# A change to a kernel

A Trainium2 kernel in raw Bass. Each change is traced through the code before it is run; then its result is given, and at the end why.

## The inputs

From the reference program:

~~~python
D_MODEL = 1024
BATCH = 1
SEQ = 512
DEPTH = 2
GRID_W = 64
CTX_LEN = 256
EPS = 1e-6
N_MIXERS = 3
POOL_SLOT, ATTN_SLOT, SGU_SLOT = 0, 1, 2
N_POOL_LAYERS = len(range(POOL_SLOT, DEPTH, N_MIXERS))
N_ATTN_LAYERS = len(range(ATTN_SLOT, DEPTH, N_MIXERS))
N_SGU_LAYERS = len(range(SGU_SLOT, DEPTH, N_MIXERS))
CTX_LAST_READER = max([i for i in range(DEPTH) if i % N_MIXERS == ATTN_SLOT], default=-1)
POOL_WINDOWS = (2, 4, 8, 16)
POOL_GROUPS = len(POOL_WINDOWS)
POOL_CH = D_MODEL // POOL_GROUPS
HEAD_DIM = 64
N_Q_HEADS = D_MODEL // HEAD_DIM
N_KV_HEADS = 4
Q_PER_KV = N_Q_HEADS // N_KV_HEADS
Q_DIM = N_Q_HEADS * HEAD_DIM
KV_DIM = N_KV_HEADS * HEAD_DIM
QKV_DIM = Q_DIM + 2 * KV_DIM
ROPE_THETA = 10000.0
ROPE_AXIS_DIM = HEAD_DIM // 2
Q_BLOCK = 128
CHUNK = 128
SGU_WIDTH = D_MODEL
SGU_CH = 128
SGU_GROUPS = SGU_WIDTH // SGU_CH
N_EXPERT_GROUPS = 4
EXPERTS_PER_GROUP = 4
N_EXPERTS = N_EXPERT_GROUPS * EXPERTS_PER_GROUP
TOPK_IN_GROUP = 2
D_EXPERT = 256
def setup_inputs(seed=0):
    out = dict(first_inputs(seed))
    for name, value in second_inputs(seed + 1).items():
        if name != "x":
            out[name + "_2"] = value
    return out
def setup_inputs(seed=0):
    import zlib
    import numpy as np
    out = dict(_drawn_inputs(seed))
    spreads = {}
    factors = {'norm1_g': 4.539,
     'pool_ls': 3.415,
     'attn_qg': 8.0,
     'attn_kg': 8.0,
     'moe_brg': 20.754,
     'moe_bre': 37.401,
     'norm2_g': 6.733,
     'pool_b': 3.188,
     'ffn_conv_b_2': 20.933,
     'norm_gains_2': 4.614}
    for name, (base, spread) in spreads.items():
        noise = np.random.default_rng([zlib.crc32(name.encode()), seed]).standard_normal(out[name].shape)
        drawn = base * np.exp(spread * noise) if base else spread * noise
        out[name] = __import__('jax').numpy.asarray(drawn.astype(out[name].dtype))
    for name, factor in factors.items():
        out[name] = (out[name] * factor).astype(out[name].dtype)
    return out
~~~

## The kernel

This version passes the check below. Parts that the changes do not touch are left out, as marked.

~~~python
import numpy as np
import concourse.bass as bass
from concourse import mybir
F32 = mybir.dt.float32
F32R = mybir.dt.float32r
BF16 = mybir.dt.bfloat16
I32 = mybir.dt.int32
U32 = mybir.dt.uint32
ALU = mybir.AluOpType
ACT = mybir.ActivationFunctionType
AX = mybir.AxisListType
NOV = (11, 7)
EPS = 1e-6
NEG = -1e30
BIG = 4096.0
CELL = 2048
CELLS = 9
# ... lines 18 to 20 left out
    at = 0
# ... lines 22 to 33 left out
    def wait_ge(self, s, value):
        if value > self.passed.get(s.num, 0):
            self.e.wait_ge(s, value)
            self.passed[s.num] = value
class Ring:
    def __init__(self, nc, view):
        self.full = [nc.alloc_semaphore(f"ring_full{i}") for i in range(CELLS)]
        self.n, self.over = [0] * CELLS, [None] * CELLS
        self.cells, self.at, self.view, self.of = CELLS, 0, view, {}
    def restart(self, cells, at=0):
        self.cells, self.at = cells, at
    def place(self, key, src, n, over):
        k = -(-n // CELL)
        at = self.at + -self.at % k
        if at % self.cells + k > self.cells:
            at += self.cells - at % self.cells
        c = at % self.cells
        self.at = at + k
        before = [self.over[i] for i in range(c, c + k) if self.over[i] is not None]
        for i in range(c, c + k):
            self.over[i] = over
        self.n[c] += 16
        self.of[key] = (c, n, src, self.full[c], self.n[c], before)
    def ap(self, key):
        c, n = self.of[key][:2]
        return self.view[:, c * CELL:c * CELL + n]
# ... lines 60 to 64 left out
def build(nc, A):
    T, V, S, G, Y = nc.tensor, nc.vector, nc.scalar, nc.gpsimd, nc.sync
    pe, dve, act, pool, sp = Engine(T), Engine(V), Engine(S), Engine(G), Engine(Y)
    sem = nc.alloc_semaphore
    where, top = {}, [16512]
    def place(name, shape, dt, offset=None):
        if offset is None:
            n = 2 if dt == BF16 else 4
            for k in shape[1:]:
                n *= k
            offset, top[0] = top[0], top[0] + n + -n % 32
            assert top[0] <= 229344, (name, top[0])
        where[name] = offset
        return nc.alloc_sbuf_tensor_at(name, shape, dt, offset=offset)
# ... lines 79 to 81 left out
    XL = place("XL", [128, 8, 512], F32)
    XH = sb("XH", 8448)
    XC, HB = XH[:, 0:2048].rearrange("p (c n) -> p c n", n=256), XH[:, 2048:8448]
    cells = sb("ring", CELL * CELLS)
    mod = place("mod", [128, 2, 48, 2], F32)
# ... lines 87 to 96 left out
    slots = place("slots", [128, 16, 2], I32)
# ... lines 98 to 107 left out
    PB = place("PB", [128, 2, 6, 128], BF16, where["work"] + 14336 * 4)
    INFO = place("INFO", [128, 6, 16, 12], BF16, where["work"] + 15104 * 4)
    SEL = place("SEL", [128, 6, 12], BF16, where["work"] + 15680 * 4)
    PS = nc.alloc_psum_tensor("PS", [128, 8, 512], F32)
    def C(name):
        return cst[:, CST[name][0]:CST[name][0] + CST[name][1]]
# ... lines 114 to 126 left out
    def W(off, *shape):
        return view(work, off, *shape)
    def mm(out, l, r, start, stop):
        return T.matmul(out, l, r, start=start, stop=stop, skip_group_check=True)
# ... lines 131 to 134 left out
    ident = C("ident")
# ... lines 136 to 139 left out
    sq_act, sq_dve, st_add, st_sqrt, st_rcp, st_bc = [sem("stat_" + n) for n in ("sq_act", "sq_dve", "added", "sqrt", "rcp", "spread")]
    md_a, md_b = sem("mod_scaled"), sem("mod_shifted")
    pw_win, pl_mm, pl_y, pl_x = [sem("pool_" + n) for n in ("window", "product", "y", "x")]
    rt_lg, rt_lt, rt_tr, rt_exp, rt_m, rt_rk, rt_blk = [sem("route_" + n) for n in ("logits", "biased", "turned", "exp", "chosen", "rank", "blocks")]
    th_tr, th_c, ht_out = sem("token_turned"), sem("token_copied"), sem("token_stored")
    in_p, in_mm, in_i = [sem("slot_" + n) for n in ("onehot", "info", "index")]
    xg = [sem(f"rows_landed{i}") for i in range(3)]
    mo_turn, mo_xa, mo_xd, mo_sg, mo_hd, mo_ht, mo_hc, mo_dn, mo_ya, mo_yd = [sem("moe_" + n) for n in (
# ... lines 148 to 154 stand in the diff
    sx_h, sx_l = sem("qk_hi"), sem("qk_lo")
    sm_s, sm_b, sm_m, sm_e, sm_r, sm_x, sm_y, sm_n, sm_t, sm_ta, sm_td, sm_pv = [sem("soft_" + n) for n in (
# ... lines 157 to 159 left out
    w_hi, w_lo, w_done = sem("weight_hi"), sem("weight_lo"), sem("weight_products")
# ... lines 161 to 163 left out
    an_t, an_xp, an_xd = sem("add_scaled"), sem("add_pool"), sem("add_dve")
    sk_q, sk_k, sk_z, sk_aa, sk_ad, sk_e, sk_ln, sk_s, sk_h, sk_l, sk_c, sk_t, sk_v = [sem("stick_" + n) for n in (
        "q", "k", "z", "abs_act", "abs_dve", "exp", "log", "sum", "hi", "lo", "cumulated", "a", "values")]
    dq, dk, dz = sem("dil_q"), sem("dil_k"), [sem(f"dil_bias{i}") for i in range(3)]
    fu_r, fu_a, fu_d, fu_s, fu_f, fx_h, fx_l, fd_ca = [sem("ffn_" + n) for n in ("scaled", "tap2", "taps", "silu", "f", "f_hi", "f_lo", "copied_act")]
    po_half, fd_mm, own = sem("out_first_half"), sem("ffn_down_chunk"), sem("dve_step")
# ... lines 170 to 179 stand in the diff
                if call == 3 or CALLS[call][2] and c % 2:
                    nd += 1
                    SQ[call, c] = (sq_dve, nd)
                else:
# ... lines 184 to 189 stand in the diff
    UNIT, STREAM, part_of = [], {}, {}
    def experts(layer, shift):
        name, first = f"exp{layer}", len(UNIT)
# ... lines 193 to 207 stand in the diff
        ring.place(("wq", n), A["wq"][n], 4096, (at_p, 4 * n + 8))
    ring.restart(4)
    for n in range(16, 24):
        ring.place(("wmod", n), A["wmod"][1, n - 12], 4096, (ad_rows, 4 * n - 44))
    def stream(name, units, places, early, later=None, order=None, over=()):
        first = len(UNIT)
        STREAM[name] = (first, places, early, later or early, order or range(places), over or (0,) * places)
        for key, src, n, cut, many in units:
# ... lines 216 to 219 left out
        L = 1024 // kc
        return lambda key, i: ring.cut(key, kc, n)[:, :, i * L:(i + 1) * L]
    def by_rows(kc, n):
        L = 1024 // n
# ... lines 224 to 228 left out
    stream("wo", [(("wo", n), A["wo"][n], 4096, by_columns(8, 512), 4) for n in range(2)], 5, 3, 5)
# ... lines 230 to 235 stand in the diff
           [(("sbo", n), A["sbo"][n], 4096, by_columns(8, 512), 4) for n in range(2)], 3, 3)
# ... lines 237 to 242 left out
        name, key, cut, i = UNIT[p]
        first, places, early, later, order, over = STREAM[name]
        before = first - over[p - first] if p - first < places else p - places + 1
# ... lines 246 to 249 left out
        src = cut(key, i)
        hi, lo = [RS[:, order[(p - first) % places], x, :].rearrange("p (a n) -> p a n", a=src.shape[1]) for x in range(2)]
        return key, src, hi, lo, before
    def ahead(name, i, late=True):
        first, places, early, later, order, over = STREAM[name]
        return min(part_of[name].stop, first + i + (later if late else early))
    def landed(key):
        return ring.of[key][3:5]
    htok, lt, hT = W(0, 6, 1024), W(6144, 2, 128), [W(6400 + i * 256, 2, 128) for i in range(2)]
    yb = [W(i * 1024, 1024) for i in range(2)]
    xs = [W(9216 + i * 1024, 1024) for i in range(3)]
# ... lines 261 to 267 stand in the diff
    HL = HB[:, 0:4096].rearrange("p (c n) -> p c n", n=512)
    PH = HB[:, :].rearrange("p (c n) -> p c n", n=800)
# ... lines 270 to 281 left out
    oh, tb, rel = HB[:, 0:2304], HB[:, 2304:4608], HB[:, 4608:4632]
# ... lines 283 to 287 left out
        return PS[:, 2 * h:2 * h + 2, :].rearrange("p a n -> p (a n)")[:, 0:768]
# ... lines 289 to 295 stand in the diff
    def hs(k, cols=slice(0, 512)):
# ... lines 297 to 332 left out
    def pe_program():
# ... lines 334 to 347 left out
        def stat_add(call, c):
            s, n, both = CALLS[call]
            i = SEQ[call, c] % 4
            pe.wait_ge(*SQ[call, c])
            for j in range(n // 128):
                x = mm(PS[32 * j:32 * j + 32, s, 0:128], C("mean"), sq[:, i, j * 128:(j + 1) * 128], c == 0, c == 7)
            x.then_inc(st_add, 1)
        def stat_spread(call):
            s, n, both = CALLS[call]
            pe.wait_ge(st_rcp, call + 1)
            for j in range(n // 128):
                x = mm(PS[:, 2 + s, j * 128:(j + 1) * 128], C("sel")[0:n // 4, j * 128:(j + 1) * 128],
                       rs[0:n // 4, s, :], True, True)
            x.then_inc(st_bc, 1)
        def stat(*calls):
            for c in range(8):
                for call in calls:
                    stat_add(call, c)
            for call in calls:
                stat_spread(call)
# ... lines 368 to 438 left out
        def info(layer, nt, e):
# ... lines 440 to 446 stand in the diff
            for hf in range(2):
# ... lines 448 to 454 left out
        def moe(layer, nt):
# ... lines 456 to 504 left out
            for i in range(NOV[layer]):
                before = dict(pe.passed)
                with T.If(r > i):
                    pe.wait_ge(d_sem, 5 * i + 1)
                    for t in range(nt):
                        x = mm(PS[:, 5, 0:12], PB[:, 0, t, :], SEL[:, t, :], t == 0, t == nt - 1)
                    x.then_inc(p_sem, 1)
# ... lines 512 to 518 stand in the diff
                    up_products(2, xT, w.rearrange("p (k n) -> p k n", n=512)).then_inc(p_sem, 1)
                    pe.wait_ge(d_sem, 5 * i + 4)
                    pe.wait_ge(mo_hc, at + 16)
# ... lines 522 to 524 left out
                    pe.wait_ge(mo_ya, at + 16)
                    pe.wait_ge(mo_yd, at + 16)
                    for hf in range(2):
                        for k in range(2):
# ... lines 529 to 563 stand in the diff
                w = ring.cut(key, 8, 512)
# ... lines 565 to 571 stand in the diff
                n = (512, 256)[ITEMS[j][2]]
                pe.wait_ge(md_a, 48)
# ... lines 574 to 576 left out
            def turned(j):
                if ITEMS[j][3]:
                    pe.wait_ge(at_n, j + 1)
                    pe.wait_ge(at_s, TURNED.index(j) - 1)
                    mm(PS[:, 4 + j % 2, :], C("rot"), a_kn[j % 2], True, True).then_inc(at_r, 1)
            def v_rows(i):
                t = V_ORDER[i]
# ... lines 584 to 590 stand in the diff
# ... lines 591 to 713 left out
        def project_rows(first, b0, i, call=None, turns=((),) * 8):
# ... lines 715 to 745 left out
        def project_out(first, kc, src_of, base, po, call, banks, made=0):
# ... lines 747 to 753 left out
            stat_add(call, 7)
            stat_spread(call)
# ... lines 756 to 762 stand in the diff
# ... lines 763 to 960 left out
        stat_spread(2)
        stat_spread(3)
# ... lines 963 to 973 stand in the diff
        ffn(1)
    def act_program():
        made = {name: part_of[name].start for name in STREAM}
        def copy(out, x, **kw):
            return S.activation(out, x, ACT.Copy, **kw)
# ... lines 979 to 990 left out
        def square(call, c, x, ready, value):
            act.wait_ge(st_add, SEQ[call, c] - 3)
            act.wait_ge(ready, value)
            S.activation(sq[:, SEQ[call, c] % 4, 0:x.shape[-1]], x, ACT.Square).then_inc(sq_act, 1)
        def table(s):
            S.activation(tiny[:, s:s + 1], C("eps"), ACT.Sqrt)
        def root(call):
# ... lines 998 to 1014 stand in the diff
# ... lines 1015 to 1048 left out
        def moe(layer, nt):
# ... lines 1050 to 1085 left out
            for i in range(NOV[layer]):
                before = dict(act.passed)
                with S.If(r > i):
                    act.wait_ge(p_sem, 5 * i + 2)
                    copy(xT[:, 0:4, :].rearrange("p a n -> p (a n)"), PS[:, 0, :]).then_inc(a_sem, 1)
                    act.wait_ge(p_sem, 5 * i + 3)
                    S.activation(sg[0], PS[:, 2, 0:256], ACT.Silu).then_inc(a_sem, 1)
                    act.wait_ge(p_sem, 5 * i + 4)
                    copy(hT[0].rearrange("p a n -> p (a n)"), PS[:, 4, 0:256]).then_inc(a_sem, 1)
                    act.wait_ge(p_sem, 5 * i + 5)
                    act.wait_ge(ys[0], 16 * (8 * layer + 8))
                    act.wait_ge(y_sem, 16 * i)
                    act.wait_ge(d_sem, 5 * i + 2)
                    copy(yb[0][:, 0:512], PS[:, 6, :], scale=gates[:, 15, 2:3]).then_inc(a_sem, 1)
                act.passed = before
# ... lines 1101 to 1117 stand in the diff
                act.wait_ge(at_b, j - 1)
# ... lines 1119 to 1124 left out
            def v_rows(i):
                act.wait_ge(at_v, i + 1)
                copy(Vt[:, V_ORDER[i], :], PS[:, 7, 0:256]).then_inc(at_vc, 1)
            def split_qk(i):
                what, n = QK[i]
                act.wait_ge(at_o, 10)
# ... lines 1131 to 1137 stand in the diff
                else:
# ... lines 1139 to 1188 left out
        def sums_copied(p, b, rl, at):
            act.wait_ge(sm_x, at + p + 1)
            act.wait_ge(sm_n, at + p)
            copy(rl, PS[:, b, :]).then_inc(sm_y, 1)
        def hi_parts(i, name, late):
# ... lines 1194 to 1200 stand in the diff
                if n == 4:
                    split_hi(name, late[0])
# ... lines 1203 to 1369 left out
        for call in (0, 1):
# ... lines 1371 to 1378 left out
        root(2)
# ... lines 1380 to 1391 stand in the diff
        stick()
# ... lines 1393 to 1401 left out
    def dve_program():
# ... lines 1403 to 1407 left out
        def step(i):
            stepped(i)
            dve.wait_ge(own, steps[0])
        def split_lo(name, upto):
            while made[name] < upto:
                p = made[name]
                key, src, hi, lo, before = parts(p)
                dve.wait_ge(w_hi, p + 1)
                V.tensor_tensor(lo, src, hi.bitcast(F32), ALU.subtract).then_inc(w_lo, 1)
                made[name] += 1
# ... lines 1418 to 1435 left out
        def square(call, c, x, ready, value):
            dve.wait_ge(st_add, SEQ[call, c] - 3)
            dve.wait_ge(ready, value)
            V.tensor_tensor(sq[:, SEQ[call, c] % 4, 0:x.shape[-1]], x, x, ALU.mult).then_inc(sq_dve, 1)
# ... lines 1440 to 1443 left out
            V.reciprocal(r, r).then_inc(st_rcp, 1)
# ... lines 1445 to 1451 stand in the diff
                    V.scalar_tensor_tensor(out=out(c, s), in0=X[:, c, :], scalar=aff[:, layer, k, c, s:s + 1],
                                           in1=PS[:, 2 + s, 0:n], op0=ALU.mult, op1=ALU.mult).then_inc(md_a, 1)
# ... lines 1454 to 1502 left out
        def route(layer, nt):
# ... lines 1504 to 1509 left out
            def new(*shape):
                n = 1
                for s in shape:
                    n *= s
                at[0] += n
                assert at[0] <= 8448
                return W(at[0] - n, *shape)
            def bc(x, axis, shape):
                return x.unsqueeze(axis).to_broadcast([128, *shape])
            def first_max(x, val, onehot, mx):
                step(V.tensor_reduce(val, x, AX.X, ALU.max))
                step(V.tensor_tensor(onehot, x, bc(val, 2, (nt, 4)), ALU.is_equal))
                step(V.tensor_tensor(onehot, onehot, bc(C("desc"), 1, (nt, 4)), ALU.mult))
# ... lines 1523 to 1529 stand in the diff
            cmp_, be = new(NOV[layer], 16), new(NOV[layer])
            gs, dd = W(8448, nt, 4), W(8480, nt)
            gl, E = L[:, :, 0:4], L[:, :, 4:20].rearrange("p t (g e) -> p t g e", e=4)
            Gb = G1.unsqueeze(3).to_broadcast([128, nt, 4, 4])
            def flat_e(x):
                return x.rearrange("p t g e -> p t (g e)")
# ... lines 1536 to 1561 left out
            step(V.tensor_tensor(ge, flat_e(S1), bc(c1, 2, (nt, 16)), ALU.mult))
# ... lines 1563 to 1569 stand in the diff
                    step(V.tensor_tensor(ge, ge, info[:, :, :, k], ALU.subtract))
# ... lines 1571 to 1592 left out
        def moe(layer, nt, overflow):
# ... lines 1594 to 1600 stand in the diff
                step(V.tensor_reduce(gates[:, e, 0:3], PS[:, 5, 64 + 16 * e:76 + 16 * e].rearrange("p (a b) -> p a b", b=4),
                                     AX.X, ALU.add))
                V.tensor_scalar(slots[:, e, :], gates[:, e, 0:2], BIG, None, ALU.add).then_inc(in_i, 1)
            def hidden(b):
                dve.wait_ge(mo_sg, at + b + 1)
                dve.wait_ge(mo_ht, at + b - 1)
                V.tensor_tensor(hd[b % 2], sg[b % 2], PS[:, 2 + b % 2, 256:512], ALU.mult).then_inc(mo_hd, 1)
            def turned(b):
# ... lines 1609 to 1654 left out
            for i in range(NOV[layer]):
                before = dict(dve.passed)
                with V.If(r > i):
# ... lines 1658 to 1672 left out
                    V.tensor_reduce(chosen, big.rearrange("p t e c -> p t c e"), AX.X, ALU.add).then_inc(o_step, 1)
                    dve.wait_ge(o_step, 11 * i + 9)
                    V.tensor_copy(SEL[:, 0:nt, :], chosen).then_inc(o_step, 1)
                    V.tensor_tensor(PB[:, 0, 0:nt, :], place_of.unsqueeze(2).to_broadcast([128, nt, 128]),
                                    C("iota").unsqueeze(1).to_broadcast([128, nt, 128]), ALU.is_equal).then_inc(d_sem, 1)
                    dve.wait_ge(p_sem, 5 * i + 1)
                    dve.wait_ge(ys[1], 16 * (8 * layer + 8))
                    dve.wait_ge(y_sem, 16 * i)
                    dve.wait_ge(a_sem, 4 * i)
                    V.tensor_reduce(gates[:, 15, 0:3], PS[:, 5, 0:12].rearrange("p (a b) -> p a b", b=4),
                                    AX.X, ALU.add).then_inc(o_step, 1)
                    dve.wait_ge(o_step, 11 * i + 11)
                    V.tensor_scalar(slots[:, 15, :], gates[:, 15, 0:2], BIG, None, ALU.add).then_inc(d_sem, 1)
# ... lines 1686 to 1694 left out
        def rows_lo(i, n):
            c = ORDER[i][n]
            dve.wait_ge(nm_h, 8 * i + n + 1)
# ... lines 1698 to 1720 stand in the diff
            scaled(2, 0, (4, 5), lambda c, s: HT[:, c, 0:512] if s == 0 else HT[:, c, 512:768], 10)
# ... lines 1722 to 2041 left out
        for call in (0, 1):
# ... lines 2043 to 2054 left out
        dve.wait_ge(pw_win, 4)
# ... lines 2056 to 2067 stand in the diff
        ffn(1)
    def pool_program():
        def moe(layer, nt):
            at, rows = 16 * layer, 128 * nt
            def gather(e):
# ... lines 2073 to 2075 left out
                G.indirect_dma_start(xs[e % 3], None, A["tokens"][0:rows, :],
                                     bass.IndirectOffsetOnAxis(slots[:, e, 0:1].bitcast(U32), 0),
                                     bounds_check=rows - 1, oob_is_err=False).then_inc(xg[e % 3], 16)
# ... lines 2079 to 2086 stand in the diff
                if b + 3 < 16:
# ... lines 2088 to 2091 left out
            w_sem, x_sem, y_sem, p_sem, a_sem, d_sem = ov[layer]
            pool.wait_ge(rt_blk, layer + 1)
            r = G.value_load(blk[0:1, 31:32], min_val=0, max_val=31)
            for i in range(NOV[layer]):
                before = dict(pool.passed)
                with G.If(r > i):
                    pool.wait_ge(d_sem, 5 * i + 2)
                    pool.wait_ge(mo_turn, 2 * (at + 16))
                    G.indirect_dma_start(xs[0], None, A["tokens"][0:rows, :],
                                         bass.IndirectOffsetOnAxis(slots[:, 15, 0:1].bitcast(U32), 0),
                                         bounds_check=rows - 1, oob_is_err=False).then_inc(x_sem, 16)
                    pool.wait_ge(a_sem, 4 * i + 4)
                    pool.wait_ge(d_sem, 5 * i + 5)
# ... lines 2105 to 2110 stand in the diff
            for n in range(0, 8, 1 if a < 3 else 2):
# ... lines 2112 to 2140 left out
    def sp_program():
        def load(*key):
            c, n, src, full, value, before = ring.of[key]
            for s, v in before:
                sp.wait_ge(s, v)
            Y.dma_start(ring.ap(key), src).then_inc(full, 16)
        def overflow(layer):
# ... lines 2148 to 2151 left out
            for i in range(NOV[layer]):
                before = dict(sp.passed)
                with Y.If(r > i):
                    sp.wait_ge(p_sem, 5 * i)
                    e = Y.value_load(blk[0:1, i:i + 1], min_val=0, max_val=31)
                    Y.dma_start(ring.ap(("wup", 16 * layer + 15)),
# ... lines 2158 to 2172 stand in the diff
        Y.dma_start(XL[:, :, :], A["xT"].rearrange("(c p) n -> p c n", p=128)).then_inc(ld_x, 16)
        Y.dma_start(XC[:, :, :], A["ctxT"].rearrange("(c p) n -> p c n", p=128)).then_inc(ld_xc, 16)
        Y.dma_start(W(12000, 2048), A["poolw"]).then_inc(ld_work, 16)
# ... lines 2176 to 2184 left out
        for e in range(3, 16):
            load("wup", e)
# ... lines 2187 to 2196 stand in the diff
        for n in range(16, 24):
# ... lines 2198 to 2207 left out
        for e in range(19, 32):
# ... lines 2209 to 2211 left out
            if e == 19:
                sp.wait_ge(th_c, 20)
# ... lines 2214 to 2221 stand in the diff
        for key in keys[keys.index(("sbqk", 0)):]:
# ... lines 2223 to 2271 left out
    rows, gw = 8, 64
# ... lines 2273 to 2283 left out
    oh = np.zeros((33, 9, 256), f)
# ... lines 2285 to 2299 left out
def kernel(**inputs):
# ... lines 2301 to 2305 left out
    def put(name, v, rows=128):
# ... lines 2307 to 2327 left out
    wq = wqkv[:, :1024].reshape(1024, 16, 64)[:, heads].reshape(1024, 1024)
# ... lines 2329 to 2344 left out
        "wkv": _tiles(wqkv[:, 1024:], 512)[0], "wq": _tiles(wq, 512), "wo": _tiles(wo, 512),
# ... lines 2346 to 2355 left out
    A = {k: nc.dram_tensor("in_" + k, list(v.shape), F32, kind="ExternalInput").ap() for k, v in arrays.items()}
    A["out"] = nc.dram_tensor("out_x", [1024, 512], F32, kind="ExternalOutput").ap()
    A["tokens"] = nc.dram_tensor("tokens", [768, 1024], F32, kind="Internal").ap()
    A["ys"] = nc.dram_tensor("ys", [1536, 1024], F32, kind="Internal").ap()
    A["tab"] = nc.dram_tensor("tab", [8, 2304], F32, kind="Internal").ap()
# ... lines 2361 to 2363 left out
~~~

## The check

Each version is built for the chip and then run in the instruction-level simulator with its race detector on. The run must end, and the outputs must be finite and agree with the reference within bounds. A version can fail by a data race, a semaphore race, a deadlock, NaN or inf, wrong values, a read of memory that it has not written, or a refusal by the build. The simulator fills memory that was never written with NaN and refuses most reads of bytes that still belong to an earlier tile.

## Change 1, to the kernel above

~~~diff
--- before.py
+++ after.py
@@ -148,7 +148,7 @@
         "turned", "x_hi", "x_lo", "silu", "hidden", "hidden_turned", "hidden_copied", "down", "y_act", "y_dve")]
     ys = [sem(f"y_stored{i}") for i in range(2)]
     ov = [[sem(f"over{layer}_{n}") for n in ("w", "x", "y", "pe", "act", "dve")] for layer in range(2)]
-    cb_y, cb_t, cb_x = sem("sum_rows"), sem("sum_turned"), sem("sum_x")
+    ye, cb_t, cb_x = sem("y_early_landed"), sem("sum_turned"), sem("sum_x")
     tb_mm, tb_c = sem("table_product"), sem("table_copied")
     at_p, at_sq, at_b, at_rt, at_n, at_r, at_s, at_o, at_v, at_vc = [sem("attn_" + n) for n in (
         "product", "square", "mean", "sqrt", "normed", "turned", "sin", "out", "v", "v_copied")]
@@ -170,10 +170,10 @@
     rt_gexp, ov_over = sem("route_gate_exp"), sem("over_all_stored")
     ov_step = [sem(f"over{layer}_step") for layer in range(2)]
     yl = [sem(f"y_landed{i}") for i in range(3)]
-    CALLS = [(0, 512, True), (1, 256, True), (0, 512, False), (1, 256, False), (0, 512, False), (1, 256, False),
+    CALLS = [(0, 512, True), (1, 256, True), (0, 512, False), (1, 256, False), (1, 256, False), (0, 512, False),
              (0, 512, False)] + [(0, 512, k == 3) for k in (0, 1, 2, 3, 0, 1, 2, 3)]
     SQ, SEQ, na, nd = {}, {}, 0, 0
-    for calls in ((0,), (1,), (2, 3), (4, 5), (6,), (7,), (8,), (9,), (10,), (11,), (12,), (13,), (14,)):
+    for calls in ((0,), (1,), (2, 3), (4,), (5,), (6,), (7,), (8,), (9,), (10,), (11,), (12,), (13,), (14,)):
         for c in range(8):
             for call in calls:
                 SEQ[call, c] = len(SEQ)
@@ -184,6 +184,9 @@
                     na += 1
                     SQ[call, c] = (sq_act, na)
     MD = (0, 16, 32, 48)
+    BEFORE = [max([k for k in range(i) if CALLS[k][0] == CALLS[i][0]], default=-1) for i in range(len(CALLS))]
+    def expert_of(b):
+        return b % 4 * 4 + b // 4
     ring = Ring(nc, cells)
     for n in range(16):
         ring.place(("wmod", n), A["wmod"][n // 12, n % 12], 4096, (ad_rows, n + 1))
@@ -193,15 +196,17 @@
         for i in range(16):
             e = 16 * layer + i
             ring.restart(CELLS, (i + shift) % 3 * 2)
-            ring.place(("wup", e), A["wexp"][e][:, 0:4096], 4096, (w_done, first + 4 * i + 4))
+            ring.place(("wup", e), A["wexp"][16 * layer + expert_of(i)][:, 0:4096], 4096, (w_done, first + 4 * i + 4))
             ring.restart(CELLS, 6 + (i + 2) % 3)
-            ring.place(("wdn", e), A["wexp"][e][:, 4096:6144], 2048, (mo_dn, 2 * e + 2))
+            ring.place(("wdn", e), A["wexp"][16 * layer + expert_of(i)][:, 4096:6144], 2048, (mo_dn, 2 * e + 2))
             UNIT.extend((name, ("wup", e), None, q) for q in range(4))
         STREAM[name] = (first, 4, 4, 4, range(4), (0,) * 4)
         part_of[name] = range(first, len(UNIT))
     def up_done(layer, b):
         return w_done, part_of[f"exp{layer}"].start + 4 * b + 4
     experts(0, 0)
+    ring.restart(CELLS, 6)
+    ring.place(("ye", 0), A["ys"][1408:1536, :], 1024, (cb_t, 16))
     ring.restart(CELLS, 2)
     ring.place(("wkv", 0), A["wkv"], 4096, (at_v, 6))
     for n in range(2):
@@ -230,6 +235,8 @@
     for i in range(4, CELLS):
         ring.over[i] = (w_done, part_of["wo"].stop)
     experts(1, 2)
+    ring.restart(CELLS, 7)
+    ring.place(("ye", 1), A["ys"][768:1024, :].rearrange("(t p) n -> p t n", p=128), 2048, (cb_t, 40))
     ring.restart(4)
     stream("stick", [(("sbv", n), A["sbv"][n], 4096, by_rows(8, 512), 4) for n in range(2)] +
            [(("sbqk", n), A["sbqk"][n], 4096, by_columns(8, 512), 4) for n in range(4)] +
@@ -261,7 +268,11 @@
     xT = W(12288, 8, 128)
     xR = [(WR[:, 12288 + i * 1024:][:, 0:1024], (SQR[:, 2:4, :].rearrange("p a n -> p (a n)"), XR[:, :])[i]) for i in range(2)]
     sg, hd = [sq[:, i, 0:256] for i in range(2)], [sq[:, i, 256:512] for i in range(2)]
-    pair = W(0, 6, 2, 1024)
+    late = W(0, 6, 1024)
+    def early(layer, t):
+        if layer == 0:
+            return HB[:, t * 1024:(t + 1) * 1024] if t < 5 else ring.ap(("ye", 0))
+        return XH[:, t * 1024:(t + 1) * 1024] if t < 2 else ring.ap(("ye", 1))[:, (t - 2) * 1024:(t - 1) * 1024]
     gates = W(8704, 16, 4)
     posm, ov_end, ov_first = W(8768, 6, 16), W(8864, 16), W(8880, 16)
     HT = HB[:, 0:6144].rearrange("p (c n) -> p c n", n=768)
@@ -289,7 +300,7 @@
     TURN = (4, 5, 7)
     def turn_out(r):
         return (sm_td, sm_ta)[r // 2 % 2], 2 * (r // 4) + r % 2 + 1
-    ITEMS = [(("wkv", 0), c * 128, s, s == 0, ("k", c)) for s in range(2) for c in range(2)] + \
+    ITEMS = [(("wkv", 0), c * 128, s, s == 0, ("k", c)) for s in (1, 0) for c in range(2)] + \
             [(("wq", j // 4), j % 4 * 128, 0, True, ("q", j)) for j in range(8)]
     TURNED = [j for j, it in enumerate(ITEMS) if it[3]]
     V_ORDER = (0, 2, 1, 3, 4, 5)
@@ -440,7 +451,7 @@
             pe.wait_ge(in_p, 16 * layer + e + 1)
             pe.wait_ge(in_i, 16 * layer + e)
             for t in range(nt):
-                x = mm(PS[:, 5, 64 + 16 * e:76 + 16 * e], PB[:, e % 2, t, :], INFO[:, t, e, :], t == 0, t == nt - 1)
+                x = mm(PS[:, 5, 64 + 16 * e:76 + 16 * e], PB[:, e % 2, t, :], INFO[:, t, expert_of(e), :], t == 0, t == nt - 1)
             x.then_inc(in_mm, 1)
         def turn_rows(src, done, value):
             pe.wait_ge(done, value)
@@ -512,7 +523,7 @@
                     pe.wait_ge(mo_xd, 2 * (at + 16))
                     first, last = turn_rows(xs[0], x_sem, 16 * (i + 1))
                     last.then_inc(p_sem, 1)
-                    pe.wait_ge(w_sem, 32 * (i + 1))
+                    pe.wait_ge(w_sem, 64 * i + 32)
                     pe.wait_ge(a_sem, 4 * i + 1)
                     pe.wait_ge(d_sem, 5 * i + 3)
                     pe.wait_ge(mo_hd, at + 16)
@@ -529,35 +540,62 @@
                             x = mm(PS[:, 6 + hf, :], hT[0][:, k, :],
                                    w2[:, 1024 * k + 512 * hf:][:, 0:512], k == 0, k == 1)
                     x.then_inc(p_sem, 1)
+                    pe.wait_ge(w_sem, 64 * (i + 1))
                 pe.passed = before
-        def combine(layer, nt):
-            ns = nt // 2 - 1
-            pe.wait_ge(mo_xd, 2 * (16 * layer + 16))
-            for c in range(8):
-                for s in range(ns):
-                    i = ns * c + s
-                    pe.wait_ge(cb_y, 6 * layer + (4, 6)[s])
-                    pe.wait_ge(cb_x, 16 * layer + i - 2 * ns + 1)
-                    for j, t in enumerate((range(4), range(4, 6))[s]):
-                        x = T.transpose(PS[:, (c % 2) * 2 + s, j * 128:(j + 1) * 128],
-                                        pair[:, t, 0, c * 128:(c + 1) * 128], ident)
-                    x.then_inc(cb_t, 1)
+        def combine_first():
+            pe.wait_ge(mo_hc, 16)
+            pe.wait_ge(in_i, 16)
+            pe.wait_ge(mo_ya, 16)
+            pe.wait_ge(mo_yd, 16)
+            for i in range(32):
+                s, c = 1 - i // 8 % 2, i % 8
+                tiles = (range(4), range(4, 6))[s]
+                if i < 16:
+                    pe.wait_ge(ye, 16)
+                    pe.wait_ge(*landed(("ye", 0)))
+                elif s:
+                    pe.wait_ge(yl[0], 16)
+                else:
+                    pe.wait_ge(yl[1], 16)
+                    pe.wait_ge(yl[2], 16)
+                pe.wait_ge(cb_x, i - 3)
+                for j, t in enumerate(tiles):
+                    src = early(0, t) if i < 16 else late[:, t, :]
+                    x = T.transpose(PS[:, 4 + i % 4, j * 128:(j + 1) * 128], src[:, c * 128:(c + 1) * 128], ident)
+                x.then_inc(cb_t, 1)
+                if i > 23:
+                    if c == 0:
+                        pe.wait_ge(mo_xd, 32)
+                    stat_add(4, c)
+        def combine_early(chunks):
+            pe.wait_ge(mo_xd, 64)
+            pe.wait_ge(mo_hd, 32)
+            pe.wait_ge(ye, 32)
+            pe.wait_ge(*landed(("ye", 1)))
+            for c in chunks:
+                pe.wait_ge(cb_x, 32 + c - 3)
+                for t in range(4):
+                    x = T.transpose(PS[:, c % 4, t * 128:(t + 1) * 128], early(1, t)[:, c * 128:(c + 1) * 128], ident)
+                x.then_inc(cb_t, 1)
         def combine_turn(c):
             pe.wait_ge(tb_c, 6)
-            pe.wait_ge(mo_xd, 64)
-            pe.wait_ge(cb_y, 10)
-            pe.wait_ge(cb_x, 16 + c - 1)
+            pe.wait_ge(yl[0], 32)
+            pe.wait_ge(yl[1], 32)
+            pe.wait_ge(cb_x, max(40, 40 + c - 1))
             for t in range(4):
-                x = T.transpose(PS[:, (c % 2) * 2 + 1, t * 128:(t + 1) * 128], pair[:, t, 0, c * 128:(c + 1) * 128], ident)
+                x = T.transpose(PS[:, (c % 2) * 2 + 1, t * 128:(t + 1) * 128], late[:, t, c * 128:(c + 1) * 128], ident)
             x.then_inc(cb_t, 1)
         def tables():
+            pe.wait_ge(mo_ya, 32)
             pe.wait_ge(ld_tab, 32)
             for i, (g, a, L) in enumerate(TABLES):
                 pe.wait_ge(tb_c, i - 2)
-                mm(PS[0:8, 3 + i % 3, 0:L], rel[0:33, g * 8:g * 8 + 8], oh[0:33, a:a + L], True, True).then_inc(tb_mm, 1)
+                mm(PS[0:8, 4 + i % 3, 0:L], rel[0:33, g * 8:g * 8 + 8], oh[0:33, a:a + L], True, True).then_inc(tb_mm, 1)
         def attention():
-            pe.wait_ge(cb_x, 14)
-            stat(4, 5)
+            for c in range(8):
+                stat_add(5, c)
+            stat_spread(4)
+            stat_spread(5)
             def product(j):
                 key, w0, s, rotated, out = ITEMS[j]
                 a, n = ((0, 512), (512, 256))[s]
@@ -565,7 +603,7 @@
                 pe.wait_ge(*landed(key))
                 pe.wait_ge(at_n, j - 2)
                 for k in range(8):
-                    pe.wait_ge(md_b, MD[2] + 8 * s + k + 1)
+                    pe.wait_ge(md_b, MD[2] + 8 * (1 - s) + k + 1)
                     x = mm(PS[:, (0, 1, 6)[j % 3], 0:n], w[:, k, w0:w0 + 128], HT[:, k, a:a + n], k == 0, k == 7)
                 x.then_inc(at_p, 1)
             def norm(j):
@@ -584,7 +622,7 @@
                 w = ring.cut(("wkv", 0), 8, 512)
                 pe.wait_ge(at_vc, i)
                 for k in range(8):
-                    pe.wait_ge(md_b, MD[2] + 8 * (t // 4) + k + 1)
+                    pe.wait_ge(md_b, MD[2] + 8 * (1 - t // 4) + k + 1)
                     x = mm(PS[:, 7, 0:256], HT[:, k, t * 128:(t + 1) * 128], w[:, k, 256:512], k == 0, k == 7)
                 x.then_inc(at_v, 1)
             for j in range(14):
@@ -756,7 +794,7 @@
         def stick():
             first = part_of["stick"].start
             project_rows(first, 4, 0, 7, ((0, 1, 2), (3, 4), (5, 6), (7,), (), (), (), ()))
-            pe.wait_ge(cb_x, 24)
+            pe.wait_ge(cb_x, 48)
             pe.wait_ge(rb_c, 1)
             pe.wait_ge(rc_c, 1)
             project_rows(first + 4, 0, 0)
@@ -963,11 +1001,13 @@
         ada_cols(11, 7)
         route(0, 6)
         moe(0, 6)
-        combine(0, 6)
+        combine_first()
         attention()
         route(1, 4)
         moe(1, 4)
+        combine_early(range(4))
         tables()
+        combine_early(range(4, 8))
         stick()
         ffn(0)
         dilated()
@@ -998,17 +1038,17 @@
             s, n, both = CALLS[call]
             r = n // 4
             act.wait_ge(st_add, SEQ[call, 7] + 1)
-            act.wait_ge(st_bc, call - 1)
+            act.wait_ge(st_bc, BEFORE[call] + 1)
             S.activation(rs[0:r, s, :], PS[0:r, s, 0:128], ACT.Sqrt, bias=C("eps")[0:r, :]).then_inc(st_sqrt, 1)
         def shifted(m, k, streams, out):
             layer = m // 2
-            for s in range(streams):
+            for i, s in enumerate(streams):
                 for c in range(8):
-                    act.wait_ge(md_a, MD[m] + 8 * s + c + 1)
+                    act.wait_ge(md_a, MD[m] + 8 * i + c + 1)
                     S.activation(out(c, s), out(c, s), ACT.Identity, bias=mod[:, layer, 24 * k + c, s:s + 1]).then_inc(md_b, 1)
         def pool_mix():
             act.wait_ge(ad_aff, 2)
-            shifted(0, 0, 2, lambda c, s: PH[:, c, 8:520] if s == 0 else PH[:, c, 536:792])
+            shifted(0, 0, (0, 1), lambda c, s: PH[:, c, 8:520] if s == 0 else PH[:, c, 536:792])
             ada(4, 6)
             ada(5, 7)
             act.wait_ge(ad_aff, 6)
@@ -1101,17 +1141,19 @@
         def tables():
             for i, (g, a, L) in enumerate(TABLES):
                 act.wait_ge(tb_mm, i + 1)
-                copy(tb[0:8, a:a + L], PS[0:8, 3 + i % 3, 0:L]).then_inc(tb_c, 1)
+                copy(tb[0:8, a:a + L], PS[0:8, 4 + i % 3, 0:L]).then_inc(tb_c, 1)
             act.wait_ge(tb_c, 6)
             S.dma_start(A["tab"][:, :], tb[0:8, :]).then_inc(tab_out, 16)
         def attention():
             table(0)
             for c in range(8):
-                for s in range(2):
-                    square(4 + s, c, (XL, XC)[s][:, c, :], cb_x, 2 * c + s + 1)
-            root(4)
+                square(4, c, XC[:, c, :], cb_x, 16 + c + 1)
+            for c in range(8):
+                if c == 4:
+                    root(4)
+                square(5, c, XL[:, c, :], cb_x, 24 + c + 1)
             root(5)
-            shifted(2, 0, 2, lambda c, s: HT[:, c, 0:512] if s == 0 else HT[:, c, 512:768])
+            shifted(2, 0, (1, 0), lambda c, s: HT[:, c, 0:512] if s == 0 else HT[:, c, 512:768])
             def product(j):
                 n = (512, 256)[ITEMS[j][2]]
                 act.wait_ge(at_p, j + 1)
@@ -1131,7 +1173,7 @@
                 act.wait_ge(at_n, 12)
                 act.wait_ge(at_p, 12)
                 copy((QP if what == "q" else KP)[n][0], Q[:, n, :] if what == "q" else K[:, n, :]).then_inc(sx_h, 1)
-            act.wait_ge(cb_t, 16)
+            act.wait_ge(cb_t, 32)
             for j in range(14):
                 if j < 12:
                     product(j)
@@ -1194,7 +1236,7 @@
             table(0)
             call = 7 + 2 * i
             for n, c in enumerate(ORDER[i]):
-                act.wait_ge(*((an_xp, 8 * i - 8 + n + 1) if i else (cb_x, 16 + c + 1)))
+                act.wait_ge(*((an_xp, 8 * i - 8 + n + 1) if i else (cb_x, 40 + c + 1)))
                 act.wait_ge(tab_out, 16)
                 copy(rows_out(i, HS[:, c, 0, :]), rows_in(i, XL[:, c, :]), scale=gain(i, c)).then_inc(nm_h, 1)
                 square(call, n, XL[:, c, :], st_add, SEQ[call, n] - 3)
@@ -1380,12 +1422,12 @@
         root(3)
         ada(11, 7)
         act.wait_ge(ad_aff, 8)
-        shifted(1, 1, 2, lambda c, s: HT[:, c, 0:512] if s == 0 else HT[:, c, 512:768])
+        shifted(1, 1, (0, 1), lambda c, s: HT[:, c, 0:512] if s == 0 else HT[:, c, 512:768])
         route(0, 6)
         moe(0, 6)
         attention()
         act.wait_ge(ad_aff, 12)
-        shifted(3, 1, 1, lambda c, s: HL[:, c, :])
+        shifted(3, 1, (0,), lambda c, s: HL[:, c, :])
         route(1, 4)
         moe(1, 4)
         tables()
@@ -1445,7 +1487,8 @@
         def scaled(m, k, calls, out, affined):
             layer = m // 2
             dve.wait_ge(ad_aff, affined)
-            for s, call in enumerate(calls):
+            for call in calls:
+                s = CALLS[call][0]
                 X, n = ((XL, 512), (XC, 256))[s]
                 dve.wait_ge(st_bc, call + 1)
                 for c in range(8):
@@ -1523,7 +1566,7 @@
                 step(V.tensor_reduce(mx, onehot, AX.X, ALU.max))
                 step(V.tensor_tensor(onehot, onehot, bc(mx, 2, (nt, 4)), ALU.is_equal))
             M, Mc, L = new(nt, 16), new(nt + 1, 16), new(nt, 20)
-            gmx, G1, m1, m2, m3 = new(nt), new(nt, 4), new(nt), new(nt), new(nt)
+            gmx, G1, m1, m2, m3, lower = new(nt), new(nt, 4), new(nt), new(nt), new(nt), new(nt, 4)
             EM, ein, v1, O1, v2, O2, e2 = new(nt, 4, 4), new(nt, 4), new(nt), new(nt, 4), new(nt), new(nt, 4), new(nt, 4)
             S1, S2, gw, den, c1, c2 = new(nt, 4, 4), new(nt, 4, 4), new(nt), new(nt), new(nt), new(nt)
             ge, g2, ci, nbf = new(nt, 16), new(nt, 16), new(16).bitcast(I32), new(16)
@@ -1563,7 +1606,11 @@
             step(V.tensor_tensor(g2, flat_e(S2), bc(c2, 2, (nt, 16)), ALU.mult))
             step(V.tensor_tensor(ge, ge, g2, ALU.add))
             info = INFO[:, 0:nt, :, :]
-            step(V.tensor_scalar(info[:, :, :, 7], flat_e(S2), 128.0 * nt, None, ALU.mult))
+            step(V.tensor_tensor(m1, m2, m3, ALU.max))
+            step(V.tensor_tensor(lower, bc(C("desc"), 1, (nt, 4)), bc(m1, 2, (nt, 4)), ALU.is_equal))
+            step(V.tensor_scalar(lower, lower, 128.0 * nt, None, ALU.mult))
+            step(V.tensor_tensor(info[:, :, :, 7].rearrange("p t (g e) -> p t g e", e=4), Gb,
+                                 lower.unsqueeze(2).to_broadcast([128, nt, 4, 4]), ALU.mult))
             for k in (8, 9, 10):
                 step(V.tensor_copy(info[:, :, :, k], ge))
                 if k < 10:
@@ -1594,7 +1641,7 @@
             at = 16 * layer
             def onehot(e):
                 dve.wait_ge(in_mm, at + e - 1)
-                V.tensor_tensor(PB[:, e % 2, 0:nt, :], posm[:, 0:nt, e].unsqueeze(2).to_broadcast([128, nt, 128]),
+                V.tensor_tensor(PB[:, e % 2, 0:nt, :], posm[:, 0:nt, expert_of(e)].unsqueeze(2).to_broadcast([128, nt, 128]),
                                 C("iota").unsqueeze(1).to_broadcast([128, nt, 128]), ALU.is_equal).then_inc(in_p, 1)
             def index(e):
                 dve.wait_ge(in_mm, at + e + 1)
@@ -1698,23 +1745,25 @@
             V.scalar_tensor_tensor(out=rows_out(i, HS[:, c, 1, :]), in0=rows_in(i, XL[:, c, :]), scalar=gain(i, c),
                                    in1=rows_out(i, HS[:, c, 0, :].bitcast(F32)), op0=ALU.mult,
                                    op1=ALU.subtract).then_inc(nm_l, 1)
-        def combine(layer, nt):
-            ns = nt // 2 - 1
-            for t in range(nt):
-                dve.wait_ge(yl[t % 3], 16 * (layer * 2 + t // 3 + 1))
-                V.tensor_tensor(pair[:, t, 0, :], pair[:, t, 0, :], pair[:, t, 1, :], ALU.add).then_inc(cb_y, 1)
+        def add_rows(layer, s, c, bank, turned):
+            X, n = ((XL, 512), (XC, 256))[s]
+            dve.wait_ge(cb_t, turned)
+            dve.wait_ge(cb_x, turned - (8 if layer or turned < 17 else 16))
+            V.scalar_tensor_tensor(out=X[:, c, :], in0=PS[:, bank, 0:n], scalar=mod[:, layer, 40 + c, s:s + 1],
+                                   in1=X[:, c, :], op0=ALU.mult, op1=ALU.add).then_inc(cb_x, 1)
+        def combine_first():
+            for i in range(32):
+                add_rows(0, 1 - i // 8 % 2, i % 8, 4 + i % 4, i + 1)
+        def combine_second():
             for c in range(8):
-                for s in range(ns):
-                    X, n = ((XL, 512), (XC, 256))[s]
-                    dve.wait_ge(cb_t, 16 * layer + ns * c + s + 1)
-                    V.scalar_tensor_tensor(out=X[:, c, :], in0=PS[:, (c % 2) * 2 + (s, 1)[layer], 0:n],
-                                           scalar=mod[:, layer, 40 + c, s:s + 1], in1=X[:, c, :],
-                                           op0=ALU.mult, op1=ALU.add).then_inc(cb_x, 1)
-                if layer == 1 and c > 1:
+                add_rows(1, 0, c, c % 4, 32 + c + 1)
+            split_lo("stick", ahead("stick", 0))
+            for c in range(8):
+                add_rows(1, 0, c, (c % 2) * 2 + 1, 40 + c + 1)
+                if c > 1:
                     rows_lo(0, c - 2)
-            if layer == 1:
-                rows_lo(0, 6)
-                rows_lo(0, 7)
+            rows_lo(0, 6)
+            rows_lo(0, 7)
         def attention():
             rcp(4)
             rcp(5)
@@ -2056,12 +2105,11 @@
         scaled(1, 1, (2, 3), lambda c, s: HT[:, c, 0:512] if s == 0 else HT[:, c, 512:768], 8)
         moe(0, 6, route(0, 6))
         affine(1, 0)
-        combine(0, 6)
+        combine_first()
         attention()
         scaled(3, 1, (6,), lambda c, s: HL[:, c, :], 12)
         moe(1, 4, route(1, 4))
-        split_lo("stick", ahead("stick", 0))
-        combine(1, 4)
+        combine_second()
         stick()
         ffn(0)
         dilated()
@@ -2079,8 +2127,10 @@
             def scatter(b):
                 pool.wait_ge(mo_ya, at + b + 1)
                 pool.wait_ge(mo_yd, at + b + 1)
-                G.indirect_dma_start(A["ys"][0:2 * rows, :], bass.IndirectOffsetOnAxis(slots[:, b, 1:2].bitcast(U32), 0),
-                                     yb[b % 2], None, bounds_check=2 * rows - 1, oob_is_err=False).then_inc(ys[b % 2], 16)
+                n = rows if b >= 12 else 2 * rows
+                G.indirect_dma_start(A["ys"][0:n, :], bass.IndirectOffsetOnAxis(slots[:, b, 1:2].bitcast(U32), 0),
+                                     yb[b % 2], None, bounds_check=n - 1,
+                                     oob_is_err=False).then_inc(ys[b % 2], 16)
             for e in range(3):
                 gather(e)
             for b in range(16):
@@ -2105,6 +2155,7 @@
                     G.indirect_dma_start(A["ys"][0:2 * rows, :], bass.IndirectOffsetOnAxis(slots[:, 15, 1:2].bitcast(U32), 0),
                                          yb[0], None, bounds_check=2 * rows - 1, oob_is_err=False).then_inc(y_sem, 16)
                     pool.wait_ge(y_sem, 16 * (i + 1))
+                    pool.wait_ge(w_sem, 64 * (i + 1))
                 pool.passed = before
             G.sem_inc(ov_over, 1)
         def add_normed(a):
@@ -2158,15 +2209,31 @@
                                 A["wexp"][bass.ds(e, 1), :, 0:4096].rearrange("a p n -> (a p) n")).then_inc(w_sem, 16)
                     Y.dma_start(ring.ap(("wdn", 16 * layer + 15)),
                                 A["wexp"][bass.ds(e, 1), :, 4096:6144].rearrange("a p n -> (a p) n")).then_inc(w_sem, 16)
+                    sp.wait_ge(y_sem, 16 * (i + 1))
+                    sp.wait_ge(ye, 16 * layer + 16)
+                    sp.wait_ge(*landed(("ye", layer)))
+                    first_rows(layer, w_sem)
+                    second_rows(layer, w_sem)
                 sp.passed = before
             sp.wait_ge(ov_over, layer + 1)
+        def first_rows(layer, done):
+            n, at = (5, 2)[layer], (768, 512)[layer]
+            dst = (HB[:, 0:5120], XH[:, 0:2048])[layer].rearrange("p (t n) -> p t n", t=n)
+            Y.dma_start(dst, A["ys"][at:at + 128 * n, :].rearrange("(t p) n -> p t n", p=128)).then_inc(done, 16)
+        def second_rows(layer, done):
+            key = "ye", layer
+            Y.dma_start(ring.ap(key) if layer == 0 else ring.ap(key).rearrange("p (t n) -> p t n", t=2),
+                        ring.of[key][2]).then_inc(done, 16)
+        def early_rows(layer):
+            for i in range(2):
+                sp.wait_ge(ys[i], 16 * (8 * layer + 6))
+            first_rows(layer, ye)
         def rows(layer, nt):
-            sp.wait_ge(ys[0], 16 * (8 * layer + 8))
-            sp.wait_ge(ys[1], 16 * (8 * layer + 8))
-            src = A["ys"][0:2 * 128 * nt, :].rearrange("(c t p) n -> t p c n", c=2, p=128)
-            for t in range(nt):
-                sp.wait_ge(yl[t % 3], 16 * (layer * 2 + t // 3))
-                Y.dma_start(pair[:, t, :, :], src[t]).then_inc(yl[t % 3], 16)
+            for i in range(2):
+                sp.wait_ge(ys[i], 16 * (8 * layer + 8))
+            src = A["ys"][0:128 * nt, :].rearrange("(t p) n -> p t n", p=128)
+            for i, t in enumerate((4, 0, 2) if layer == 0 else (0, 2)):
+                Y.dma_start(late[:, t:t + 2, :], src[:, t:t + 2, :]).then_inc(yl[i], 16)
         Y.dma_start(vec[:, :], A["vec"]).then_inc(ld_vec, 16)
         Y.dma_start(cst[:, :], A["cst"]).then_inc(ld_cst, 16)
         load("wmod", 0)
@@ -2187,10 +2254,14 @@
             if e > 3:
                 load("wdn", e - 1)
         load("wdn", 15)
+        early_rows(0)
+        load("wkv", 0)
+        for s, v in ring.of["ye", 0][5]:
+            sp.wait_ge(s, v)
+        second_rows(0, ring.of["ye", 0][3])
+        load("wq", 0)
         overflow(0)
         rows(0, 6)
-        load("wkv", 0)
-        load("wq", 0)
         load("wq", 1)
         sp.wait_ge(cb_t, 16)
         Y.dma_start(rope, A["rope"]).then_inc(ld_work, 16)
@@ -2214,8 +2285,12 @@
                 Y.dma_start(oh[0:33, :], A["onehot"]).then_inc(ld_tab, 16)
                 Y.dma_start(rel[0:33, :], A["rel"]).then_inc(ld_tab, 16)
         load("wdn", 31)
+        early_rows(1)
         load("sbv", 0)
         load("sbv", 1)
+        for s, v in ring.of["ye", 1][5]:
+            sp.wait_ge(s, v)
+        second_rows(1, ring.of["ye", 1][3])
         overflow(1)
         rows(1, 4)
         keys = list(ring.of)
~~~

### Trace

1. The hunks, in order.
 - Semaphores: `cb_y` becomes `ye`. CALLS 4 and 5 swap streams; SEQ splits them into `(4,), (5,)`.
 - `BEFORE` and `expert_of` are added. Ring weights come from `expert_of(i)`. Keys `("ye",0)` (cell 6) and `("ye",1)` (cell 7) are placed.
 - `pair` (12288 words) becomes `late` (6144) plus `early` (HB, XH, ring). ITEMS puts the context first.
 - PE: INFO index, `w_sem` counts, `combine_first`, `combine_early`, `combine_turn`, tables on banks 4 to 6, attention statistics, `md_b` indices.
 - ACT: `root`, `shifted`, tables, squares, `cb_t` 32, `cb_x` 40.
 - DVE: `scaled`, `lower`, info column 7, `posm` index, `add_rows`.
 - Pool: scatter bounds, `w_sem` wait. SP: early reads, repeated reads in the overflow loop, load order.

2. Expert order. `expert_of(b)` gives 0,4,8,12 for b=0..3 and 3,7,11,15 for b=12..15. Weights, INFO column and `posm` column all use it, while the overflow path keeps true numbers from `blk`. The three base uses agree.

3. Which half of `ys`? `mx` in `first_max` is the largest `desc` left in the one-hot; the next line compares with it. Taking m2 and m3 as the two choices (the calls are left out), `max(m2, m3)` marks the lower-numbered choice if `desc` falls with the index, as picking the first maximum needs. That choice gets 128*nt, 768 or 512, both exact in bf16. The lower choice is never expert 3 of a group, so batches 12 to 15 write only the first half, and `n = rows if b >= 12` fits. The operands are [128,nt,4,4] broadcasts, legal on VectorE. `lower` adds 24 words to `new`; the starting offset is left out.

4. Early reads, layer 0. Twelve batches give six scatters per `ys` semaphore, matching `16 * (8 * layer + 6)`. `first_rows` reads 768 to 1407 into HB 0:5120 and `second_rows` 1408 to 1535 into cell 6. Does HB still hold a live HT? Scatters follow gathers, which follow the stored tokens and router results, so HT has been read. Layer 1: 512 to 767 go to XH 0:2048 (XC, last read in attention) and 768 to 1023 to cell 7.

5. Ring cells. `wdn` 13 sits at 6+(15%3)=6, and `ye` 0 waits for its `mo_dn` 28. `wkv` takes 2,3, `wq` 0 takes 4,5, `wq` 1 takes 6,7 and so waits `cb_t` 16. Overflow of layer 0 uses `wup` 15 (0,1) and `wdn` 15 (8), so the early loads do not touch it. Layer 1: `wdn` 14 is cell 7, `wup` 15 is 4,5, `wdn` 15 is 8, and sbv uses 0 to 3. No overlap.

6. `combine_first` counts. i=0..7 is XC early, 8..15 XL early, 16..23 XC late, 24..31 XL late. Bank 4+i%4 waits `cb_x` i-3, freeing the bank used at i-4. DVE waits `cb_x` turned-16 for i≥16, the earlier add to that chunk, and turned-8 otherwise, which is harmless. ACT's square of call 4 waits 17+c and of call 5 waits 25+c: the late adds.

7. Can the statistics deadlock? PE at i=24+c runs `stat_add(4,c)`, whose square needs `cb_x` 17+c, already produced. ACT reaches `root(4)` after square(5,3); that square needs `st_add` through (4,7), made at i=31 without root 4. `root(4)` waits `st_bc` 4 since BEFORE[4]=3, long past. `root(5)` waits 3. PE then adds call 5 and spreads 4, 5. The cycle does not close.

8. `scaled` runs XC then XL, so `md_a` 33 to 40 is context. `shifted(2,0,(1,0))` waits by position, and PE uses `8 * (1 - s)` and `8 * (1 - t // 4)`. All match. TURNED becomes [2,...,11]; index and j keep equal parity, so banks 4 and 5 alternate. The norm lines are left out.

9. Layer 1 banks. `combine_early` uses 0 to 3 after `mo_xd` 64 and `mo_hd` 32; tables use 4 to 6. Bank 6 waits `mo_ya` 32; bank 4 was freed by `mo_hc` before the last down product, and bank 5 by index 15 before its gather. `combine_turn` waits `tb_c` 6 and `cb_x` at least 40, so banks 0 to 6 are free. Bank 7's DVE read precedes `cb_x` 40 in the FIFO. Total `cb_x` is 48. DVE's `split_lo` moved later and needs only ACT's `w_hi`, due before ACT's wait on `cb_x` 41.

10. Overflow counts. Per trip `w_sem` gains wup, wdn, first_rows, second_rows: 64. PE waits 32, 96, ... for the weights; the third and fourth increments follow `y_sem`, so cannot meet that wait. PE and Pool both wait 64(i+1).

11. Is overflow scatter i=0, into `A["ys"][0:2*rows]`, ordered after the base early reads? SP waits `ye` only after `y_sem`, so no direct wait exists. The path is wup and wdn on SP's queue, then `w_sem` 32, then PE, ACT and DVE, then the scatter. The Trainium skill (DMA) says a completed later descriptor on one engine and queue guarantees earlier ones have finished reading, and that the semaphore write lands after earlier writes of that engine. Both transfers have 128 as outer dimension, so k=16 and every engine is covered. On the chip the reads are done; a detector that counts only explicit waits could object, and only if r>0.

12. The overwrite of HB by overflow `first_rows` waits `ye` and `landed`, and every PE read of `early` follows `w_sem` 64(i+1). Closed.

13. `late` is W(0:6144), over `yb` at 0:2048. `rows` waits all eight `ys` counts, and `overflow` waits `ov_over`, so `yb` is free. hT starts at 6400, outside.

14. The rope load keeps `sp.wait_ge(cb_t, 16)`, which now means only the early transposes. If rope lay inside W(0:6144) it would strike `late`, still read through `cb_t` 32. Its placement is left out; anywhere in 6144 to 12288, formerly `pair`, the old wait sufficed and still suffices. ACT's matching wait did move to 32. No finding can rest on this.

15. Weighing: no printed line gives a certain fault. The riskiest new access is the early read of `ys` beside the first overflow scatter, closed by the same-queue rule behind `pe.wait_ge(w_sem, 64 * i + 32)`; rope's placement is second. Both would be races if they failed. The forecast is a pass, with moderate confidence.

Verdict before the run: it passes the check (chance of passing: 57 in 100).

### Result

The version passed the check. It also gave the right result on a Trainium2 chip.

## Why change 1 passed

A near version was refused by the build:

~~~text
AssertionError: scalar_tensor_tensor: in1 lowers to [[15872, 128], [4, 6], [0, 4], [1, 4]], which has 3 free dimensions of more than one element; the compiler back end takes at most two besides the partition dimension (contiguous dimensions merge: slice or rearrange the operand so that they do, or issue one scalar_tensor_tensor per outer index) (the compiler back end: "ScalarTensorTensor instruction requires 2D or 3D inputs")
  line 2438, in kernel: build(nc, A)
  line 2303, in build: dve_program()
  line 2109, in dve_program: moe(0, 6, route(0, 6))
  line 1611, in route: step(V.scalar_tensor_tensor(out=info[:, :, :, 7].rearrange("p t (g e) -> p t g e", e=4), in0=Gb, scalar=128.0 * nt,
~~~

From that version to this one (the hunks that bear on the fault; 12 others are left out):

~~~diff
--- before.py
+++ after.py
@@ -1607,8 +1607,9 @@
             step(V.tensor_tensor(ge, ge, g2, ALU.add))
             info = INFO[:, 0:nt, :, :]
-            step(V.tensor_tensor(m1, m2, m3, ALU.min))
-            step(V.tensor_tensor(upper, bc(C("desc"), 1, (nt, 4)), bc(m1, 2, (nt, 4)), ALU.is_equal))
-            step(V.scalar_tensor_tensor(out=info[:, :, :, 7].rearrange("p t (g e) -> p t g e", e=4), in0=Gb, scalar=128.0 * nt,
-                                        in1=upper.unsqueeze(2).to_broadcast([128, nt, 4, 4]), op0=ALU.mult, op1=ALU.mult))
+            step(V.tensor_tensor(m1, m2, m3, ALU.max))
+            step(V.tensor_tensor(lower, bc(C("desc"), 1, (nt, 4)), bc(m1, 2, (nt, 4)), ALU.is_equal))
+            step(V.tensor_scalar(lower, lower, 128.0 * nt, None, ALU.mult))
+            step(V.tensor_tensor(info[:, :, :, 7].rearrange("p t (g e) -> p t g e", e=4), Gb,
+                                 lower.unsqueeze(2).to_broadcast([128, nt, 4, 4]), ALU.mult))
             for k in (8, 9, 10):
                 step(V.tensor_copy(info[:, :, :, k], ge))
~~~

The easiest place to break was a build rule, not an ordering. Column 7 of INFO needs the group mask times the mark of the lower choice, over tokens, groups and experts.

The near version did this in one `V.scalar_tensor_tensor`, with `upper.unsqueeze(2).to_broadcast([128, nt, 4, 4])` as `in1`. The message prints that operand as `[4, 6], [0, 4], [1, 4]`. The zero step in the middle keeps the dimensions from merging, so three free dimensions remain where this instruction takes at most two. That rule comes from the message.

The passing version first scales the small mask with `V.tensor_scalar(lower, lower, 128.0 * nt, None, ALU.mult)`, then multiplies with `V.tensor_tensor`. The run shows that form accepted with the same broadcast shape. The Trainium skill's page on DVE scalar operands agrees: it describes `s3s3d3_tt` as three 3-D patterns without an immediate, so the scaling needs its own instruction.

The near version also placed its halves the other way; its 12 other differing hunks are not printed. The build stopped first, so those differences are not run.

The early read of `ys` holds because batches 12 to 15 are expert 3 of each group, never the lower of two choices. They therefore write only the half bounded by `n = rows if b >= 12 else 2 * rows`.

The trace in hindsight. The forecast was right. Steps 3 to 7 decided it: the half split, ring cells, `cb_x` counts and absence of a cycle recount correctly. 

Step 3 called the new operands "legal on VectorE" without giving the limit that separates `tensor_tensor` from `scalar_tensor_tensor`, the point the near version broke.

Step 10 left one thing out: SP can issue the next trip's `wup` before `second_rows` lands, so a middle trip's `64 * (i + 1)` can be met by a mixture. The next `64 * i + 32` and the last trip's count are exact.

Steps 3, 8, 9 and 14 rest partly on left-out lines. The pass closes rope's placement for this run. Whether any overflow trip ran is not printed, so steps 10 to 12 stay untested there.

To carry over. When a broadcast product is fused with a constant into `scalar_tensor_tensor`, count each operand's free dimensions after merging; a zero step in the middle keeps three, and this instruction takes at most two besides the partition dimension.
